# Cooperative issue scheduler: odd-step pacing of side-task matmuls, and event publication in the attention pipeline

A Trainium2 kernel in Tile, reviewed for correctness before it was run.

## The reference

~~~python
import math
import jax, jax.numpy as jnp
from jax import lax
import numpy as np
D_MODEL = 2048
BATCH = 1
SEQ = 256
DEPTH = 2
N_META = 16
BLOCK = 128
WINDOW = 128
META_PAD = BLOCK - N_META
HEAD_DIM = 64
N_Q_HEADS = 16
N_KV_HEADS = 4
Q_PER_KV = N_Q_HEADS // N_KV_HEADS
ATTN_WIDTH = N_Q_HEADS * HEAD_DIM
KV_WIDTH = N_KV_HEADS * HEAD_DIM
SSM_WIDTH = D_MODEL // 2
SSM_GROUP = 16
SSM_GROUPS = SSM_WIDTH // SSM_GROUP
SSM_STATE = 64
DT_MIN = 1e-3
DT_MAX = 1e-1
D_FF = 4 * D_MODEL
N_BUCKETS = 32
MAX_DISTANCE = 128
DN_ALPHA = (2 * DEPTH) ** 0.25
DN_BETA = (8 * DEPTH) ** -0.25
LN_EPS = 1e-5
NEG_INF = -1e30
IN_WIDTH = ATTN_WIDTH + 2 * KV_WIDTH + SSM_WIDTH + 2 * D_MODEL
SPLITS = [ATTN_WIDTH, ATTN_WIDTH + KV_WIDTH, ATTN_WIDTH + 2 * KV_WIDTH,
          ATTN_WIDTH + 2 * KV_WIDTH + SSM_WIDTH]
kernel_name = 'hybrid_s5_swa_gated_deepnorm'
def layer_norm(x, g, b):
    xf = x.astype(jnp.float32)
    mu = jnp.mean(xf, axis=-1, keepdims=True)
    xc = xf - mu
    var = jnp.mean(xc * xc, axis=-1, keepdims=True)
    y = xc * lax.rsqrt(var + LN_EPS) * g.astype(jnp.float32) + b.astype(jnp.float32)
    return y.astype(x.dtype)
def t5_bucket(dist):
    n = jnp.maximum(dist, 0)
    max_exact = N_BUCKETS // 2
    nf = jnp.maximum(n, 1).astype(jnp.float32)
    large = max_exact + (jnp.log(nf / max_exact) / math.log(MAX_DISTANCE / max_exact)
                         * (N_BUCKETS - max_exact)).astype(jnp.int32)
    large = jnp.minimum(large, N_BUCKETS - 1)
    return jnp.where(n < max_exact, n, large)
def band_layout(n_blocks):
    blk = jnp.arange(n_blocks, dtype=jnp.int32)[:, None]
    j = jnp.arange(BLOCK, dtype=jnp.int32)[None, :]
    q_pos = blk * BLOCK + j
    k_meta = jnp.broadcast_to(j, (n_blocks, BLOCK))
    k_prev = (blk - 1) * BLOCK + j
    k_pos = jnp.concatenate([k_meta, k_prev, q_pos], axis=1)
    dist = q_pos[:, :, None] - k_pos[:, None, :]
    kp = k_pos[:, None, :]
    is_meta_seg = (jnp.arange(3 * BLOCK) < BLOCK)[None, None, :]
    meta_ok = kp >= META_PAD
    real_ok = (kp >= BLOCK) & (dist < WINDOW)
    valid = (dist >= 0) & jnp.where(is_meta_seg, meta_ok, real_ok)
    return dist, valid
def sliding_window_attention(q, k, v, attn_bias, sinks):
    b, lp, _ = q.shape
    nb = lp // BLOCK
    q = q.reshape(b, nb, BLOCK, N_KV_HEADS, Q_PER_KV, HEAD_DIM)
    def bands(t):
        t = t.reshape(b, nb, BLOCK, N_KV_HEADS, HEAD_DIM)
        meta = jnp.broadcast_to(t[:, :1], t.shape)
        prev = jnp.pad(t[:, :-1], ((0, 0), (1, 0), (0, 0), (0, 0), (0, 0)))
        return jnp.concatenate([meta, prev, t], axis=2)
    kb, vb = bands(k), bands(v)
    s = jnp.einsum('bnqkgd,bnskd->bnkgqs', q, kb).astype(jnp.float32) * (HEAD_DIM ** -0.5) + attn_bias
    sink = sinks.astype(jnp.float32).reshape(1, 1, N_KV_HEADS, Q_PER_KV, 1, 1)
    m = jnp.maximum(jnp.max(s, axis=-1, keepdims=True), sink)
    p = jnp.exp(s - m)
    p = p / (jnp.sum(p, axis=-1, keepdims=True) + jnp.exp(sink - m))
    o = jnp.einsum('bnkgqs,bnskd->bnqkgd', p.astype(vb.dtype), vb)
    return o.reshape(b, lp, ATTN_WIDTH)
def s5_mixer(u, lam_re, lam_im, log_step, b_re, b_im, c_re, c_im, d_skip, w_glu):
    bsz, L, _ = u.shape
    uf = u.astype(jnp.float32).reshape(bsz, L, SSM_GROUPS, SSM_GROUP)
    lr, li = lam_re.astype(jnp.float32), lam_im.astype(jnp.float32)
    dt = jnp.exp(log_step.astype(jnp.float32))[:, None]
    decay = jnp.exp(lr * dt)
    ar, ai = decay * jnp.cos(li * dt), decay * jnp.sin(li * dt)
    den = lr * lr + li * li
    nr, ni = ar - 1.0, ai
    zr = (nr * lr + ni * li) / den
    zi = (ni * lr - nr * li) / den
    br_, bi_ = b_re.astype(jnp.float32), b_im.astype(jnp.float32)
    bbar_re = zr[..., None] * br_ - zi[..., None] * bi_
    bbar_im = zr[..., None] * bi_ + zi[..., None] * br_
    xr = jnp.einsum('blgp,gnp->blgn', uf, bbar_re)
    xi = jnp.einsum('blgp,gnp->blgn', uf, bbar_im)
    a_r = jnp.broadcast_to(ar, (1, L) + ar.shape)
    a_i = jnp.broadcast_to(ai, (1, L) + ai.shape)
    def combine(e1, e2):
        a1r, a1i, b1r, b1i = e1
        a2r, a2i, b2r, b2i = e2
        return (a1r * a2r - a1i * a2i,
                a1r * a2i + a1i * a2r,
                a2r * b1r - a2i * b1i + b2r,
                a2r * b1i + a2i * b1r + b2i)
    _, _, hr, hi = lax.associative_scan(combine, (a_r, a_i, xr, xi), axis=1)
    y = (jnp.einsum('blgn,gpn->blgp', hr, c_re.astype(jnp.float32))
         - jnp.einsum('blgn,gpn->blgp', hi, c_im.astype(jnp.float32))
         + d_skip.astype(jnp.float32) * uf)
    y = jax.nn.gelu(y.reshape(bsz, L, SSM_WIDTH))
    y = y * jax.nn.sigmoid(y @ w_glu.astype(jnp.float32))
    return y.astype(u.dtype)
def hybrid_layer(h, attn_bias, in_proj, gate_b, sinks, lam_re, lam_im, log_step, b_re, b_im,
                 c_re, c_im, d_skip, w_glu, w_attn_up, w_ssm_up, w_out, ln_mix_g, ln_mix_b,
                 w_mlp_up, w_mlp_down, ln_mlp_g, ln_mlp_b):
    z = h @ in_proj
    q, k, v, u, g = jnp.split(z, SPLITS, axis=-1)
    gates = jax.nn.sigmoid((g + gate_b).astype(jnp.float32)).astype(h.dtype)
    g_attn, g_ssm = jnp.split(gates, 2, axis=-1)
    pad = ((0, 0), (META_PAD, 0), (0, 0))
    y_attn = sliding_window_attention(jnp.pad(q, pad), jnp.pad(k, pad), jnp.pad(v, pad),
                                      attn_bias, sinks)[:, META_PAD:]
    y_ssm = s5_mixer(u, lam_re, lam_im, log_step, b_re, b_im, c_re, c_im, d_skip, w_glu)
    mixed = (g_attn * (y_attn @ w_attn_up) + g_ssm * (y_ssm @ w_ssm_up)) @ w_out
    h = layer_norm(DN_ALPHA * h + mixed, ln_mix_g, ln_mix_b)
    f = jnp.square(jax.nn.relu(h @ w_mlp_up)) @ w_mlp_down
    return layer_norm(DN_ALPHA * h + f, ln_mlp_g, ln_mlp_b)
def setup_inputs(seed: int = 0) -> dict:
    key = jax.random.key(seed)
    ks = jax.random.split(key, 32)
    f32 = jnp.float32
    def nrm(k, shape, scale):
        return jax.random.normal(k, shape, f32) * scale
    G, N, P = SSM_GROUPS, SSM_STATE, SSM_GROUP
    n_idx = jnp.arange(N, dtype=f32)
    return {
        'x': nrm(ks[0], (BATCH, SEQ, D_MODEL), 1.0),
        'meta_tokens': nrm(ks[1], (N_META, D_MODEL), 1.0),
        'ln_emb_g': 1.0 + nrm(ks[2], (D_MODEL,), 0.02),
        'ln_emb_b': nrm(ks[3], (D_MODEL,), 0.02),
        'rel_bias': nrm(ks[4], (N_BUCKETS, N_Q_HEADS), 0.5),
        'in_proj': nrm(ks[5], (DEPTH, D_MODEL, IN_WIDTH), D_MODEL ** -0.5),
        'gate_b': nrm(ks[6], (DEPTH, 2 * D_MODEL), 0.02),
        'attn_sinks': nrm(ks[7], (DEPTH, N_Q_HEADS), 0.5),
        'ssm_lambda_re': -0.5 + nrm(ks[8], (DEPTH, G, N), 0.01),
        'ssm_lambda_im': math.pi * n_idx + nrm(ks[9], (DEPTH, G, N), 0.01),
        'ssm_log_step': jax.random.uniform(ks[10], (DEPTH, G), f32, math.log(DT_MIN), math.log(DT_MAX)),
        'ssm_b_re': nrm(ks[11], (DEPTH, G, N, P), (2 * P) ** -0.5),
        'ssm_b_im': nrm(ks[12], (DEPTH, G, N, P), (2 * P) ** -0.5),
        'ssm_c_re': nrm(ks[13], (DEPTH, G, P, N), 0.5 ** 0.5),
        'ssm_c_im': nrm(ks[14], (DEPTH, G, P, N), 0.5 ** 0.5),
        'ssm_d': nrm(ks[15], (DEPTH, G, P), 0.5),
        'ssm_w_glu': nrm(ks[16], (DEPTH, SSM_WIDTH, SSM_WIDTH), SSM_WIDTH ** -0.5),
        'w_attn_up': nrm(ks[17], (DEPTH, ATTN_WIDTH, D_MODEL), ATTN_WIDTH ** -0.5),
        'w_ssm_up': nrm(ks[18], (DEPTH, SSM_WIDTH, D_MODEL), SSM_WIDTH ** -0.5),
        'w_out': nrm(ks[19], (DEPTH, D_MODEL, D_MODEL), DN_BETA * D_MODEL ** -0.5),
        'ln_mix_g': 1.0 + nrm(ks[20], (DEPTH, D_MODEL), 0.02),
        'ln_mix_b': nrm(ks[21], (DEPTH, D_MODEL), 0.02),
        'w_mlp_up': nrm(ks[22], (DEPTH, D_MODEL, D_FF), D_MODEL ** -0.5),
        'w_mlp_down': nrm(ks[23], (DEPTH, D_FF, D_MODEL), DN_BETA * D_FF ** -0.5),
        'ln_mlp_g': 1.0 + nrm(ks[24], (DEPTH, D_MODEL), 0.02),
        'ln_mlp_b': nrm(ks[25], (DEPTH, D_MODEL), 0.02),
    }
def reference(x, meta_tokens, ln_emb_g, ln_emb_b, rel_bias, in_proj, gate_b, attn_sinks,
              ssm_lambda_re, ssm_lambda_im, ssm_log_step, ssm_b_re, ssm_b_im, ssm_c_re, ssm_c_im,
              ssm_d, ssm_w_glu, w_attn_up, w_ssm_up, w_out, ln_mix_g, ln_mix_b,
              w_mlp_up, w_mlp_down, ln_mlp_g, ln_mlp_b):
    bsz, seq, _ = x.shape
    meta = jnp.broadcast_to(meta_tokens[None].astype(x.dtype), (bsz, N_META, D_MODEL))
    h = layer_norm(jnp.concatenate([meta, x], axis=1), ln_emb_g, ln_emb_b)
    n_blocks = (seq + BLOCK) // BLOCK
    dist, valid = band_layout(n_blocks)
    bias = rel_bias.astype(jnp.float32)[t5_bucket(dist)]
    bias = bias.transpose(0, 3, 1, 2).reshape(n_blocks, N_KV_HEADS, Q_PER_KV, BLOCK, 3 * BLOCK)
    attn_bias = jnp.where(valid[:, None, None], bias, NEG_INF)
    for l in range(DEPTH):
        h = hybrid_layer(h, attn_bias, in_proj[l], gate_b[l], attn_sinks[l],
                         ssm_lambda_re[l], ssm_lambda_im[l], ssm_log_step[l],
                         ssm_b_re[l], ssm_b_im[l], ssm_c_re[l], ssm_c_im[l], ssm_d[l],
                         ssm_w_glu[l], w_attn_up[l], w_ssm_up[l], w_out[l],
                         ln_mix_g[l], ln_mix_b[l], w_mlp_up[l], w_mlp_down[l],
                         ln_mlp_g[l], ln_mlp_b[l])
    return h[:, N_META:]
_drawn_inputs = setup_inputs
def setup_inputs(seed=0):
    import zlib
    import numpy as np
    out = dict(_drawn_inputs(seed))
    spreads = {}
    factors = {'ln_emb_b': 2.702,
     'gate_b': 64.0,
     'attn_sinks': 38.423,
     'ssm_lambda_re': 200.0,
     'ssm_w_glu': 4.421,
     'rel_bias': 2.725,
     'ssm_lambda_im': 24.88,
     'ssm_log_step': 27.232,
     'ssm_b_re': 33.992,
     'ssm_b_im': 34.384,
     'ssm_c_re': 34.264,
     'ssm_c_im': 34.624}
    for name, (base, spread) in spreads.items():
        noise = np.random.default_rng([zlib.crc32(name.encode()), seed]).standard_normal(out[name].shape)
        drawn = base * np.exp(spread * noise) if base else spread * noise
        out[name] = __import__('jax').numpy.asarray(drawn.astype(out[name].dtype))
    for name, factor in factors.items():
        out[name] = (out[name] * factor).astype(out[name].dtype)
    return out
~~~

## The kernel before

This version read memory that it had not written, or went out of bounds:

~~~text
RuntimeError: Attempt to read data for sbuf tensor aw_2913_19500 (id: 2523) accessed memory that's potentially conflicting with
  - aw_2828_19045 (line 167, id: 2462)
~~~

Parts that the change does not touch are left out, as marked.

~~~python
import math
from contextlib import ExitStack
import numpy as np
import concourse.bass as bass
import concourse.tile as tile
from concourse import mybir
from concourse._compat import with_exitstack
F32 = mybir.dt.float32
F32R = mybir.dt.float32r
I32 = mybir.dt.int32
AF = mybir.ActivationFunctionType
ALU = mybir.AluOpType
AX = mybir.AxisListType
D = 2048
SEQ = 256
DEPTH = 2
N_META = 16
NT = SEQ + N_META
KT = D // 128
N_HEADS = 16
ATTN_W = 1024
SSM_W = 1024
FF = 8192
IN_W = ATTN_W + 512 + SSM_W + 2 * D
C_Q, C_K, C_V, C_U, C_GA, C_GS = 0, 1024, 1280, 1536, 2560, 4608
NA = NT // 2
ALPHA = (2 * DEPTH) ** 0.25
EPS = 1e-5
NEG = -1e30
MAGIC = 12582912.0
NR = 384
NM = 272
NCH = FF // 2 // 128
# ... lines 34 to 46 left out
W = "the next step"
# ... lines 48 to 52 left out
class Line:
    LAG = {"pe": 200.0, "act": 130.0, "dve": 130.0, "pool": 130.0, "dma": 2000.0}
    OWN = {"pe": 0.0, "act": 130.0, "dve": 130.0, "pool": 0.0, "dma": 0.0}
# ... lines 56 to 61 left out
    def seen(self, t, who, key):
        return t + self.OWN[who] if who == key else t + self.LAG[who] + (100.0 if key == "pe" else 0.0)
    def written(self, ap, key):
        r = self.of[ap.tensor.name]
        return self.seen(r[0], r[1], key)
    def issue(self, key, args, kw, took):
        ins, outs, start = [], [], self.free[key]
        for i, x in [(i, x) for i, x in enumerate(args)] + list(kw.items()):
            r = self.of.get(x.tensor.name) if isinstance(x, bass.AP) else None
            if r is None:
                continue
            start = max(start, self.seen(r[0], r[1], key) if r[0] else 0.0)
            if i in (0, "out", "accum_out"):
                outs.append(r)
                start = max(start, self.seen(r[2], r[3], key) if r[2] and r[3] != key else 0.0)
            else:
                ins.append(r)
# ... lines 79 to 85 left out
class Metered:
    FAST = ("tensor_scalar", "tensor_copy", "tensor_scalar_mul", "tensor_scalar_add", "tensor_scalar_sub", "memset")
    def __init__(self, eng, key, line):
        self.eng, self.key, self.line = eng, key, line
    def __getattr__(self, name):
        fn = getattr(self.eng, name)
        def call(*a, **k):
            out = k.get("out", a[0] if a else None)
            n = count(out)
            if self.key == "pe":
                t = n / 2.4 + 3
                if name == "matmul" and k["rhs"].dtype != F32R:
                    m = count(k["lhsT"])
                    t *= 4.0 if m > 64 else 2.6 if m > 32 else 1.45
# ... lines 100 to 114 left out
class Slots:
    def __init__(self, line, tag, n, make):
        self.line, self.tag, self.n, self.make, self.held = line, tag, n, make, {}
    def ready(self, eng):
        out = []
        for i in range(self.n):
            if i not in self.held:
                r = self.line.slots.get(f"{self.tag}{i}")
                out.append((self.line.seen(*r[2:], eng) if r and r[2] else 0.0, i))
        return sorted(out)
    def take(self, eng, name):
        i = self.ready(eng)[0][1]
        ap = self.make(f"{self.tag}{i}", f"{self.tag}{i}_{name}")
        self.line.place(ap, f"{self.tag}{i}")
        self.held[i] = ap.tensor.name
        return ap
    def free(self, ap):
        for i, x in list(self.held.items()):
            if x == ap.tensor.name:
                del self.held[i]
    def __contains__(self, ap):
        return ap.tensor.name in self.held.values()
class Builder:
    LAND, HL = 4, 3
    SLACK, EARLY = 200.0, 100.0
    BANKS, SIDE, TMPS = 6, 3, 6
    FIRST, SPLIT, LATER, TASK = range(4)
    def __init__(self, ctx, tc, a, out):
        self.tc, self.nc, self.a, self.out = tc, tc.nc, a, out
        nc = self.nc
        self.line = Line()
        self.clk = self.line.free
        self.P, self.A, self.V, self.G, self.S = (Metered(e, k, self.line) for e, k in (
            (nc.tensor, "pe"), (nc.scalar, "act"), (nc.vector, "dve"), (nc.gpsimd, "pool"), (nc.sync, "dma")))
        self.S2 = Metered(nc.scalar, "dma", self.line)
        mk = lambda n, **k: ctx.enter_context(tc.tile_pool(name=n, **k))
        self.sb = mk("sb", bufs=1)
        self.ps = mk("ps", bufs=1, space=bass.MemoryType.PSUM)
        self.dr = mk("dr", bufs=1, space=bass.MemoryType.DRAM)
        bank = lambda shape: lambda tag, name: self.ps.tile(shape, F32, name=name, tag=tag, bufs=1)
        self.banks = Slots(self.line, "bank", self.BANKS, bank([128, 512]))
        self.pair = Slots(self.line, "pair", 1, bank([128, 2, 512]))
        self.tmps = Slots(self.line, "tmp", self.TMPS, lambda tag, name: self.sb.tile([128, NT], F32, name=name, tag=tag, bufs=1))
        self.side = set()
        self.front, self.tasks, self.at, self.rank = [], [], {}, {}
        self.turns, self.alias = {}, {}
        self.dbg = lambda: 0
        self.step = self.epoch = self.waits = 0
        self.n = 0
    def t(self, tag, shape, dt=F32, bufs=1):
        self.n += 1
        tag = self.alias.get(tag, tag)
        ap = self.sb.tile(shape, dt, name=f"{tag}_{self.n}", tag=tag, bufs=bufs)
        i = self.turns[tag] = self.turns.get(tag, -1) + 1
        self.line.place(ap, (tag, i % bufs))
        return ap
    def dbl(self, i, dt=F32):
        return self.t(f"D{i}", [128, 2, NT], dt)
    def get(self, slots, eng):
        while not slots.ready(eng):
            self.force()
        self.n += 1
        return slots.take(eng, self.n)
    def tmp(self):
        return self.get(self.tmps, "act")
    def psum(self, side=False):
        p = self.get(self.banks, "pe")
        if side:
            self.side.add(p.tensor.name)
        return p
    def free(self, ap):
        self.side.discard(ap.tensor.name)
        for x in (self.banks, self.pair, self.tmps):
            x.free(ap)
    def room(self, slots, n=1, eng="pe"):
        if slots is self.banks and len(self.side) + n > self.SIDE:
            return None
        r = slots.ready(eng)
        return r[n - 1][0] if len(r) >= n else None
    def when(self, slots, eng):
        return lambda: (eng, self.room(slots, 1, eng)) if self.room(slots, 1, eng) is not None else None
    def mm(self, out, lhsT, rhs, start=True, stop=True):
        self.P.matmul(out, lhsT=lhsT, rhs=rhs, start=start, stop=stop)
    def start(self, gen, first=False):
        self.tasks.insert(0 if first else len(self.tasks), gen)
        self.at[gen], self.rank[gen] = ("dve", 0.0), (self.TASK, None)
        return gen
    def own(self, gen, rank=2, bank=None):
        self.front.append(gen)
        self.rank[gen] = rank, bank
        self.advance(gen)
    def advance(self, gen):
        try:
            c = next(gen)
            self.at[gen] = ("step", self.epoch) if isinstance(c, str) else c
        except StopIteration:
            (self.front if gen in self.front else self.tasks).remove(gen)
    def after(self, eng, *aps):
        return eng, max([self.line.seen(self.line.last, self.line.who, eng)] + [self.line.written(x, eng) for x in aps])
    def pick(self, limit, gens=None):
        free, best = self.clk, None
        for g in gens or self.front + self.tasks:
            if g.gi_running:
                continue
            c = self.at[g]
            if callable(c):
                c = c()
                if c is None:
                    continue
            eng, t = c
            if eng == "step":
                if t == self.epoch:
                    continue
                eng, t = "dve", 0.0
            t = max(t, free[eng]) if eng != "dma" else 0.0
            if limit and t > free["pe"] + (self.EARLY if eng == "pe" else self.SLACK):
                continue
            rank, bank = self.rank[g]
            if limit and eng == "pe" and rank == self.TASK and self.step % 2:
                continue
            if bank is not None and bank not in self.banks:
                rank = self.LATER
            if best is None or (t, rank) < best[:2]:
                best = t, rank, g
        return best and best[2]
    def pump(self):
        while True:
            g = self.pick(True)
            if g is None:
                return
            self.advance(g)
    def force(self):
        g = self.pick(False)
        if g:
            self.advance(g)
        else:
            self.epoch += 1
            self.waits += 1
            assert self.waits < 10000, (self.banks.held, self.pair.held, self.tmps.held, [(g.__qualname__, self.at[g]) for g in self.front + self.tasks], self.dbg())
    def drain(self, gen):
        self.rank[gen] = self.FIRST, None
        while gen in self.tasks:
            self.force()
    def play(self, lists, ev):
        at, done = [0] * len(lists), [(0.0, "dma")] * len(lists)
        self.dbg = lambda: [(n, at[n], len(x), x[at[n]][1] if at[n] < len(x) else 0) for n, x in enumerate(lists)]
        while True:
            best, left = None, False
            for n, x in enumerate(lists):
                if at[n] < len(x):
                    left = True
                    eng, need, _, _ = x[at[n]]
                    t = max(self.line.seen(*done[n], eng), self.clk[eng]) if eng != "dma" else 0.0
                    for k in need:
                        k = k() if callable(k) else ev.get(k)
                        if k is None:
                            break
                        t = max(t, self.line.seen(*k, eng) if isinstance(k, tuple) else k)
                    else:
                        if best is None or t < best[0]:
                            best = t, n, eng
            if not left:
                return
            if best is None:
                yield W
                continue
            t, n, eng = best
            yield eng, t
            f, gives = lists[n][at[n]][2:]
            f()
            done[n] = self.line.last, self.line.who
            for k in gives:
                ev[k] = done[n]
            at[n] += 1
    def run(self, steps):
        land, hl = {}, {}
        def load(i):
            if i < len(steps):
                a, b = steps[i].cols
                land[i] = self.t("wl", [128, 1024], F32, self.LAND)[:, :a * b].rearrange("p (a b) -> p a b", a=a)
                self.S.dma_start(out=land[i], in_=steps[i].w)
        def split(i):
            a, b = steps[i].cols
            hi, lo = (self.t(x, [128, 1024], F32R, self.HL)[:, :a * b].rearrange("p (a b) -> p a b", a=a) for x in ("wh", "wo"))
            w = land.pop(i)
            t = max(self.line.written(w, "act"), self.line.seen(*self.line.of[hi.tensor.name][2:], "act"))
            yield lambda: ("act", t) if i >= self.HL or (len(self.H) >= i if i else hasattr(self, "normed")) else None
            self.A.copy(hi, w)
            yield self.after("dve")
            self.V.tensor_tensor(out=lo, in0=w, in1=f32(hi), op=ALU.subtract)
            hl[i] = hi, lo
            load(i + self.LAND)
        for i in range(self.LAND):
            load(i)
        yield
        for i in range(self.HL):
            self.own(split(i), self.SPLIT if i else self.FIRST)
        for i, s in enumerate(steps):
            self.step = i
            self.epoch += 1
            if s.pre:
                s.pre()
            while True:
                try:
                    if s.need:
                        s.need()
                    if i in hl:
                        break
                except KeyError:
                    pass
                self.force()
            s.mm(*hl.pop(i))
            if i + self.HL < len(steps):
                self.own(split(i + self.HL), self.SPLIT)
            self.pump()
        while self.front:
            self.force()
        yield
    def gemm(self, w, c0, ms, nk, xs, n, evac, wide=2, r0=0, pre=None):
        steps, ms = [], list(ms)
        for g in range(0, len(ms), wide):
            group = ms[g:g + wide]
            ku = 8 // len(group)
            ps = {}
            for k0 in range(0, nk, ku):
                r, c = r0 + 128 * k0, c0 + 128 * group[0]
                src = w[r:r + 128 * ku, c:c + 128 * len(group)].rearrange("(k p) c -> p k c", p=128)
                def need(k0=k0, ku=ku):
                    for k in range(k0, k0 + ku):
                        xs(k)
                def mm(whi, wlo, k0=k0, ku=ku, ps=ps, group=group):
                    for j, m in enumerate(group):
                        if k0 == 0:
                            ps[m] = self.psum()
                        p, c = ps[m][:, :n], slice(128 * j, 128 * j + 128)
                        for i in range(ku):
                            k = k0 + i
                            hi, lo = xs(k)
                            self.mm(p, whi[:, i, c], hi, k == 0, False)
                            self.mm(p, whi[:, i, c], lo, False, False)
                            self.mm(p, wlo[:, i, c], hi, False, k == nk - 1)
                        if k == nk - 1:
                            self.own(evac(m, p), self.FIRST, p)
                steps.append(Step(src, (ku, 128 * len(group)), mm, need, pre if not steps else None))
        return steps
    def constants(self):
# ... lines 361 to 376 left out
        self.dcol = lambda l, h: c[:, 224 + 8 * l + h:225 + 8 * l + h]
        yield "pe", self.line.written(r2, "pe")
        p = self.psum(True)
        self.P.transpose(p[:, 128:240], r2[:112, :128], self.ident[:112, :112])
        self.A.copy(c[:, 128:240], p[:, 128:240])
# ... lines 382 to 387 left out
        self.S.dma_start(out=self.par_mask, in_=a["parity"])
        while self.step < 4:
            yield W
        yield "pe", self.line.written(rows, "pe")
        p = self.psum(True)
        self.P.transpose(p[:, 0:128], rows[:, :128], self.ident)
        self.A.activation(out=c[:, 0:64], in_=p[:, 0:64], func=AF.Copy, scale=0.5)
# ... lines 395 to 401 left out
    def bias_vectors(self):
# ... lines 403 to 415 left out
        for i in range(4):
            self.S.dma_start(out=self.negsink_m[32 * i:32 * i + 32], in_=bass.AP(sk.tensor, sk.offset + 4 * i, [[0, 32], [1, 4]]))
        while self.step < 4:
            yield W
        self.V.tensor_scalar_mul(self.negsink, self.negsink, -1.0)
        self.V.tensor_scalar_mul(self.negsink_m, self.negsink_m, -1.0)
        yield self.when(self.pair, "pe")
        p = self.get(self.pair, "pe")
        p0, p1 = p[:, 0], p[:, 1]
        self.mm(p0[:16, :NR], rb[:33, :16], ohf[0][:33, :NR])
# ... lines 426 to 431 left out
        self.fr_d = self.dr.tile([16, NR], F32, name="fr_d")
        self.fm_d = self.dr.tile([16, NM], F32, name="fm_d")
# ... lines 434 to 452 left out
    def exp_op(self, x, k, p, si):
        V = self.V
# ... lines 455 to 469 left out
    def s5_params(self):
# ... lines 471 to 477 left out
        M, P, N = ALU.mult, ALU.add, ALU.subtract
# ... lines 479 to 549 left out
        parf = self.par.rearrange("p a b -> p (a b)")
        t = self.line.written(q(0), "pe")
        yield lambda: ("pe", max(self.room(self.pair), t)) if self.room(self.pair) is not None else None
        p = self.get(self.pair, "pe")
        for i in range(9):
            self.P.transpose(p[:, i // 8, 64 * (i % 8):64 * (i % 8) + 64], q(i), self.ident[:64, :64])
# ... lines 556 to 613 left out
    def phase_table(self, l):
        yield from self.seeds(l, self.V)
        self.table = self.dr.tile([16, 128, 4 * NA], F32, name="turns")
# ... lines 617 to 660 left out
    def embed_put(self, k, mv, rs, nm):
        V, A, xt, rows = self.V, self.A, self.xt, self.rows
        c = k // 4
        if k % 4 == 0:
            for i in (1, 0, 2):
                n = rows[i][0]
                x = xt[i, c][:n]
                if i == 1 and c == 0:
                    yield "act", self.line.written(nm, "act")
                    A.activation(out=x, in_=x, func=AF.Identity, scale=rs[:n, i:i + 1], bias=nm[:n, i:i + 1])
# ... lines 671 to 673 left out
            self.normed = c
        room = self.when(self.banks, "pe")
        yield lambda: room() if getattr(self, "normed", -1) >= c else None
        p = self.psum()
# ... lines 678 to 686 left out
        self.H[k] = h
    def hi_lo(self, dst, src, sl, half=False):
        yield self.after("act")
        hi, lo = dst[:, 0, sl], dst[:, 1, sl]
# ... lines 691 to 699 left out
    def rsqrt(self, out, v, shape, tag):
        V = self.V
# ... lines 702 to 718 left out
    def ln_add(self, m, x):
# ... lines 720 to 722 left out
        if m == 0:
            yield self.after("pe")
            p = self.get(self.pair, "pe")
            self.mm(p[:, 0, :n], self.onemean, x)
            yield self.after("act")
# ... lines 728 to 765 left out
    def ln_end(self, s):
        V, A = self.V, self.A
        n, T0 = s["n"], s["T0"]
        if s["which"]:
            self.alias.update([x for m in range(KT) for x in ((f"H{m}", self.spare(m)), (self.spare(m), f"H{m}"))])
        yield self.after("pe")
        p = self.get(self.pair, "pe")
        self.mm(p[:, 0, :n], self.onemean, s["s1"])
        self.mm(p[:, 1, :n], self.onemean, s["s2"])
# ... lines 775 to 787 left out
    def ln_put(self, s, k):
        V, A = self.V, self.A
        x, col = s["xs"][k], self.gcol(s["which"], s["l"], k)
        g, b = self.cols[:, col:col + 1], self.cols[:, col + 32:col + 33]
        yield lambda: ("act", self.room(self.tmps, 1, "act")) if self.room(self.tmps, 3, "act") is not None else None
        u = self.tmp()[:, :s["n"]]
        A.activation(out=u, in_=s["nm"], func=AF.Identity, scale=g, bias=b)
# ... lines 795 to 825 left out
    def attention(self, l, last):
        V, A = self.V, self.A
        V_, P_, A_ = "dve", "pe", "act"
# ... lines 829 to 835 left out
        def flip_k(b):
            x["k", b] = self.psum(True)
            self.mm(x["k", b][:, :NT], self.swap, kk(b, 0))
        def put_k(b):
            A.copy(kk(b, 1), x["k", b][:, :NT])
            self.free(x["k", b])
        def flip_v():
            p = x["v"] = self.psum(True)
            for c in range(2):
                for b in range(2):
# ... lines 846 to 849 left out
        def flip_m():
            p = x["m"] = self.psum(True)
            for s in range(4):
                for b in range(2):
# ... lines 854 to 862 left out
        meta = []
        if not last:
            bm, sm, w = self.t("bm", [128, 4, 16]), self.t("smeta", [128, 4, 32]), self.t("wmeta", [128, 4, 4])
            pt, ym = self.t("ptm", [128, 128]), self.t("ymeta", [128, 8, 16])
# ... lines 867 to 872 left out
            def m_scores():
                pp = x["pp"] = [self.psum(True), self.psum(True)]
                for h in range(16):
                    i, f = h // 4, h % 4
# ... lines 877 to 883 left out
            def m_flip():
                p = x["mp"] = self.psum(True)
                self.P.transpose(p[:, :128], sm.rearrange("p a b -> p (a b)"), self.ident)
            def m_put():
                A.copy(pt, x["mp"][:, :128])
                self.free(x["mp"])
            def m_pv():
                p = x["my"] = self.psum(True)
                for h in range(16):
                    i, f = h // 4, h % 4
                    hf = 64 * (h % 2)
                    self.mm(p[hf:hf + 64, 16 * (h // 2):16 * (h // 2) + 16], vm[:, f, 64 * i:64 * i + 64], pt[:, 32 * i:32 * i + 16])
            def m_out():
                A.copy(ym.rearrange("p a b -> p (a b)"), x["my"][:, :128])
                self.free(x["my"])
            meta = [(P_, [ax(2), ("k", 0), ("k", 1)], m_scores, ["pp"]), (V_, [], lambda: m_bias(0), []), (V_, [], lambda: m_bias(1), []),
                    (V_, [], lambda: V.tensor_reduce(out=mx, in_=s16, axis=AX.X, op=ALU.max), []),
                    (V_, [], lambda: V.scalar_tensor_tensor(out=ng, in0=mx, scalar=-1.0, in1=self.negsink_m, op0=ALU.mult, op1=ALU.min), []),
                    (V_, [], lambda: V.tensor_tensor(out=s16, in0=s16, in1=fr(ng, 0, [[1, 4], [0, 16]]), op=ALU.add), []),
                    (V_, [], lambda: V.tensor_tensor(out=es, in0=ng, in1=self.negsink_m, op=ALU.subtract), []),
                    (A_, [], lambda: A.activation(out=s16, in_=s16, func=AF.Exp), []), (A_, [], lambda: A.activation(out=es, in_=es, func=AF.Exp), []),
                    (V_, [], lambda: V.tensor_reduce(out=tot, in_=s16, axis=AX.X, op=ALU.add), []),
                    (V_, [], lambda: V.tensor_tensor(out=tot, in0=tot, in1=es, op=ALU.add), []), (V_, [], lambda: V.reciprocal(tot, tot), []),
                    (V_, [], lambda: V.tensor_tensor(out=s16, in0=s16, in1=fr(tot, 0, [[1, 4], [0, 16]]), op=ALU.mult), []),
                    (P_, [ax(1)], m_flip, []), (A_, [], m_put, []), (P_, [ax(1), "m"], m_pv, []), (A_, [], m_out, ["ym"])]
        S, W4, PT, PS, PY, T, Y = {}, {}, {}, {}, {}, {}, {}
        halves = ((0, 272), (272, 416))
        def scores(b, hh):
            h = 2 * b + hh
            r = slice(64 * hh, 64 * hh + 64)
            key = kk(h // 8, (h // 4 + hh) % 2)
            p = PS[h] = self.psum(True)
            self.mm(p[:, 0:272], q(b)[r, 144:272], key[r, :])
            self.mm(p[:, 272:416], q(b)[r, 16:144], key[r, 128:272])
        def biased(b, hh, j):
# ... lines 919 to 925 left out
            if j:
                self.free(PS.pop(h))
            if hh and j:
                del bias[b]
                if b < 6:
                    bias[b + 2] = self.load_bias(b + 2)
        def below(b, i):
            w, nsk = W4[b], fr(self.negsink, 16 * l + 2 * b, [[1, 2], [0, 2]])
            g = lambda r: w[:, r, :].rearrange("p (a b) -> p a b", a=2)
# ... lines 935 to 959 left out
        def trans(b, i):
            p = PT[b, i] = self.psum(True)
            for hh in range(2):
                s = S[2 * b + hh]
# ... lines 964 to 975 left out
        def pv(b):
            t1, t2 = T.pop((b, 0)), T.pop((b, 1))
            p = PY[b] = self.psum(True)
            kv = 64 * (b // 2)
            va, vb = vab[:, 0, kv:kv + 64], vab[:, 1, kv:kv + 64]
            lrow = t2[:, 256:384]
            for c0, terms in ((0, lambda hh: ((vb, t2[:, 128 * hh:128 * hh + 128]), (vm[:, 2 * hh + 1, kv:kv + 64], lrow))),
                              (128, lambda hh: ((va, t1[:, 256 * hh:256 * hh + 128]), (vb, t1[:, 256 * hh + 128:256 * hh + 256]),
                                                (vm[:, 2 * hh, kv:kv + 64], lrow)))):
                two = [terms(0), terms(1)]
                for i in range(len(two[0])):
                    for hh in range(2):
                        x0, y0 = two[hh][i]
                        self.mm(p[64 * hh:64 * hh + 64, c0:c0 + 128], x0, y0, i == 0, i == len(two[0]) - 1)
        def high(b, i):
            if i == 0:
                Y[b] = self.t(f"D{b}", [128, 2, NT], F32R)
                A.copy(Y[b][:, 0, 16:], PY[b][:, :256])
            else:
                A.copy(Y[b][:, 0, :16], ym[:, b, :])
        def low(b, i):
            y = Y[b]
            if i == 0:
                V.tensor_tensor(out=y[:, 1, 16:], in0=PY[b][:, :256], in1=f32(y[:, 0, 16:]), op=ALU.subtract)
                self.free(PY.pop(b))
            else:
                V.tensor_tensor(out=y[:, 1, :16], in0=ym[:, b, :], in1=f32(y[:, 0, :16]), op=ALU.subtract)
            if last or i:
                self.Y[b] = y
        two = [(0, 0), (0, 1), (1, 0), (1, 1)]
        kept = lambda b: [("x", b - 2)] if b > 1 else []
        ls = [[] for _ in range(8)]
        for b in range(8):
            if not last:
                ls[0] += [(A_, ["y%d" % b, "ym"], lambda b=b: high(b, 1), []), (V_, [], lambda b=b: low(b, 1), [])]
            ls[1] += [(P_, [("k", b // 4), ax(1)] + (["x%d" % (b - 2)] if b > 1 else []), lambda b=b, hh=hh: scores(b, hh), ["ps%d%d" % (b, hh)]) for hh in range(2)]
            ls[2] += [(V_, ["ps%d%d" % (b, hh)], lambda b=b, hh=hh, j=j: biased(b, hh, j), []) for hh, j in two]
            ls[2] += [(V_, [], lambda b=b, i=i: below(b, i), ["s%d" % b]) for i in range(2)]
            ls[3] += [(A_, ["s%d" % b], lambda b=b, i=i: soft(b, i), ["e%d" % b] if i == 4 else []) for i in range(5)]
            ls[4] += [(V_, ["e%d" % b], lambda b=b, i=i: total(b, i), []) for i in range(2)]
            ls[4] += [(V_, [], lambda b=b, hh=hh, j=j: norm(b, hh, j), ["n%d" % b] if (hh, j) == (1, 2) else []) for hh in range(2) for j in range(3)]
            ls[5] += [(P_, ["n%d" % b, ax(1)], lambda b=b, i=i: trans(b, i), ["x%d" % b if i else "w%d" % b]) for i in range(2)] + [ (P_, ["t%d" % b, "v", "m", ax(1), "ps%d1" % (b | 1 if b & 2 else b)] + ([] if last else ["pp"]), lambda b=b: pv(b), ["pv%d" % b])]
            ls[6] += [(A_, ["wx"[i] + "%d" % b] + (["pv%d" % (b - 2)] if b > 1 else []), lambda b=b, i=i: probs(b, i), ["t%d" % b] if i else []) for i in range(2)]
            ls[7] += [(A_, ["pv%d" % b], lambda b=b: high(b, 0), ["y%d" % b]), (V_, [], lambda b=b: low(b, 0), [])]
        yield from self.play([first, copies] + ls + [meta], ev)
    def s5(self, l, last):
        nc, V, A, a = self.nc, self.V, self.A, self.a
        a0 = 8 if last else 0
        na = NA - a0
        par = self.par
        coef = lambda i, h: 64 * i + 32 * l + 4 * h
        U = lambda h: self.U[h][:, 0, :].rearrange("p (b a) -> p b a", b=2)
        X = lambda h: self.U[h][:, 1, :].rearrange("p (q a) -> p q a", q=2)
        ev, st = {}, {h: {} for h in range(8)}
        sx, vx = (lambda: self.room(self.banks)), (lambda: self.room(self.pair))
        U_ = lambda h: lambda: self.UT.get(h)
        V_, P_, A_ = "dve", "pe", "act"
        def load(h):
            bt, ct = st[h]["bt0"], st[h]["ct0"] = self.t("s5b", [128, 2, 4, 16], F32, 2), self.t("s5c", [128, 2, 64], F32, 2)
            o = (l * 64 + 8 * h) * 1024
            for i, (b, c) in enumerate((("ssm_b_re", "ssm_c_re"), ("ssm_b_im", "ssm_c_im"))):
                self.S.dma_start(out=bt[:, i], in_=bass.AP(a[b].tensor, a[b].offset + o, [[16, 128], [2048, 4], [1, 16]]))
                self.S.dma_start(out=ct[:, i], in_=bass.AP(a[c].tensor, a[c].offset + o, [[64, 128], [1, 64]]))
        def prep_b(h):
            s = st[h]
            w = {}
            def mul(i, z, ri):
                def f():
                    w[i] = self.t(f"s5w{i}", [128, 2, 4, 16])
                    V.tensor_tensor(out=w[i], in0=fr(par, coef(z, h), [[64, 2], [1, 4], [0, 16]]),
                                    in1=fr(s["bt0"], 64 * ri, [[0, 2], [16, 4], [1, 16]]), op=ALU.mult)
                return f
            def put(g2, ri, x, y, op):
                def f():
# ... lines 1050 to 1052 left out
            def flip():
                tb, p = self.tb[h % 2], self.psum(True)
                s["pb"] = p
                for q in range(2):
# ... lines 1057 to 1065 left out
            first = [("L", h)] + ([("K", h - 2), ("V", 2 * h - 3)] if h > 1 else [])
            return [(V_, first if f is fs[0] else [], f, [("T", h)] if f is fs[-1] else []) for f in fs] + \
                   [(P_, [sx], flip, []), (A_, [], get, [("B", h)])]
        def prep_c(h):
# ... lines 1070 to 1075 left out
            def flip():
                p = s["p"] = self.psum(True)
                for ri in range(2):
                    self.P.transpose(p[:, 128 * ri:128 * ri + 128], s["cn"][:, ri, :], self.ident)
# ... lines 1080 to 1095 left out
            def direct():
                tb, cc = self.tb[h % 2], s["cc"]
                p = s["p"] = self.psum(True)
                for q in range(2):
                    for ri, j in ((0, 2 * q), (0, 2 * q + 1), (1, 2 * q), (1, 2 * q + 1)):
# ... lines 1101 to 1108 left out
            return [(A_, [("L", h)] + ([("Y", h - 2)] if h > 1 else []), mask, [("M", h)]), (P_, [sx], flip, []), (A_, [], get, []),
                    (P_, [sx, ("T", h)], direct, []), (A_, [], keep, [("K", h)]), (V_, [], mul(0, P_AR), []),
                    (V_, [], mul(1, P_AI), []), (V_, [], put(0, ALU.add), []), (V_, [], put(1, ALU.subtract), [("C", h)])]
        def inject(r):
            h, q = r // 2, r % 2
            def f():
                v = st[h]["v", q] = self.get(self.pair, "pe")
                bt = st[h]["bt"]
                for ri in range(2):
# ... lines 1118 to 1121 left out
        def phases(r):
# ... lines 1123 to 1137 left out
            fs = [term(jj, i) for jj in range(2) for i in range(3)]
            return [(V_, [("F", r - 2)] if r > 1 and f is fs[0] else [], f, [("E", r)] if f is fs[-1] else []) for f in fs]
        ebc = lambda e, ri: fr(e, NA * ri, [[2 * NA, 2], [0, 2], [1, NA]])
        def chain(r):
# ... lines 1142 to 1158 left out
            def scan(jj, ri):
                def f():
                    if jj == 0 and ri == 0:
                        m["g"] = self.t("D27", [128, 2, 2, NA])
                    V.tensor_tensor_scan(out=m["g"][:, jj, ri, :], data0=fr(par, coef(P_RHO, h) + 2 * q + jj, [[0, NA]]),
# ... lines 1164 to 1170 left out
            def state(i):
# ... lines 1172 to 1175 left out
                return f
            return [(V_, [("V", r), ("E", r)], turn(0), []), (V_, [], turn(1), []), (V_, [], comb(0), []), (V_, [], comb(1), [])] + \
                   [(V_, [], scan(jj, ri), []) for ri in range(2) for jj in range(2)] + \
                   [(V_, [], back(0), []), (V_, [], back(1), [("F", r)]), (V_, [("Y", h - 1)] if h else [], state(0), []), (V_, [], state(1), [("S", r)])]
        def outp(h):
            s = st[h]
            def f():
                y = s["y"] = self.psum(True)
                cc, c1, k0 = s["cc"], s["c1"], self.k0[h % 2]
                ss = [s.pop(("s", q)) for q in range(2)]
                lo = max(a0, 1)
                for j in range(4):
                    self.mm(y[32 * j:32 * j + 32, a0:NA], k0[:, 32 * j:32 * j + 32], X(h)[:, j // 2, a0:], True, False)
                for ri in range(2):
                    for j in range(4):
                        self.mm(y[32 * j:32 * j + 32, lo:NA], c1[:, ri, j, :], ss[j // 2][:, j % 2, ri, lo - 1:NA - 1], False, ri == 1)
                for ri in range(2):
                    for j in range(4):
                        self.mm(y[32 * j:32 * j + 32, NA + a0:2 * NA], cc[:, ri, j, :], ss[j // 2][:, j % 2, ri, a0:], ri == 0, ri == 1)
            return [(P_, [sx, ("S", 2 * h + 1), ("K", h), ("C", h)], f, [("Y", h)])]
        def gelu(h):
# ... lines 1197 to 1216 left out
            def f6():
                V.scalar_tensor_tensor(out=m["t"](1), in0=c(m["z"]), scalar=0.5, in1=f32(m["t"](0)), op0=ALU.mult, op1=ALU.subtract)
                self.YG[h] = m["y"]
            return [(V_, [("Y", h)], f0, []), (A_, [], f1, []), (V_, [], f2, []), (A_, [], f3, []), (V_, [], f4, []), (A_, [], f5, []), (V_, [], f6, [])]
        def loads(h):
            return [("dma", [("M", h - 2), ("T", h - 2)] if h > 1 else [], lambda: load(h), [("L", h)])]
# ... lines 1223 to 1225 left out
    def layer(self, l, prev):
# ... lines 1227 to 1261 left out
        def q_tile(b):
            if b not in self.Q:
                self.Q[b] = self.t(f"D{b}", [128, 2, NT])
            return self.Q[b]
# ... lines 1266 to 1281 left out
        def attn_go():
            while 1 not in self.VR:
                self.force()
            ctx["attn"] = self.start(self.attention(l, last), True)
        def ev_gate(store, base, gm):
            def ev(m, p):
                yield self.after("act")
                if m // 2 not in store:
                    store[m // 2] = self.t(f"{base[0]}{base[1] + m // 2}", [128, 2, NT])
                A.activation(out=store[m // 2][:, m % 2, ts], in_=p, func=AF.Tanh, bias=self.gate_b(l, gm + m), scale=0.5)
# ... lines 1292 to 1304 left out
        YS, MX, XS, HID = {}, {}, {}, {}
        def ev_glu(m, p):
# ... lines 1307 to 1315 left out
            y = self.t(f"D{m}", [128, 2, NT], F32R)
            yield from self.hi_lo(y, s, ts, True)
            self.free(s)
            YS[m] = y
# ... lines 1320 to 1322 left out
        def ev_sup(m, p):
# ... lines 1324 to 1328 left out
            x = self.t(f"D{24 + m if m < 8 else m}", [128, 2, NT], F32R)
            yield from self.hi_lo(x, s, ts, True)
            self.free(s)
            MX[m] = x
# ... lines 1333 to 1404 left out
    def residual_tok(self, XS, s, ctx):
        R = ctx["res"] = {}
# ... lines 1407 to 1423 left out
    def down_tok(self, w, l, c, hid, ctx):
        V = self.V
# ... lines 1426 to 1476 left out
    def final_norm(self, t, ctx):
        V, A = self.V, self.A
# ... lines 1479 to 1530 left out
_INS = ["x", "meta_tokens", "ln_emb_g", "ln_emb_b", "rel_bias", "in_proj", "gate_b", "attn_sinks", "ssm_lambda_re",
        "ssm_lambda_im", "ssm_log_step", "ssm_b_re", "ssm_b_im", "ssm_c_re", "ssm_c_im", "ssm_d", "ssm_w_glu", "w_attn_up",
        "w_ssm_up", "w_out", "ln_mix_g", "ln_mix_b", "w_mlp_up", "w_mlp_down", "ln_mlp_g", "ln_mlp_b"]
def kernel(**inputs):
# ... lines 1535 to 1540 left out
    aps = {n[3:]: nc.dram_tensor(n, v.shape, mybir.dt.from_np(v.dtype), kind="ExternalInput").ap() for n, v in arrays.items()}
    out = nc.dram_tensor("out_0", (1, SEQ, D), F32, kind="ExternalOutput").ap()
# ... lines 1543 to 1547 left out
~~~

## The change

The builder interleaves attention and S5 work with the main stream of weight matmuls, and side TensorE work is meant to enter only on even weight steps. The change moves that pacing rule from `pick` into `play`, so that a pipeline whose next TensorE operation is held back can still issue VectorE and ScalarE work from its other lists. A `forced` flag, set when nothing else can advance and cleared at each step, lifts the rule so that waiting always ends. The attention softmax is now released only after both statistics operations of its head pair have been issued.

~~~diff
--- before.py
+++ after.py
@@ -159,8 +159,9 @@
         self.front, self.tasks, self.at, self.rank = [], [], {}, {}
         self.turns, self.alias = {}, {}
         self.dbg = lambda: 0
         self.step = self.epoch = self.waits = 0
+        self.forced = False
         self.n = 0
     def t(self, tag, shape, dt=F32, bufs=1):
         self.n += 1
         tag = self.alias.get(tag, tag)
@@ -229,10 +230,8 @@
             t = max(t, free[eng]) if eng != "dma" else 0.0
             if limit and t > free["pe"] + (self.EARLY if eng == "pe" else self.SLACK):
                 continue
             rank, bank = self.rank[g]
-            if limit and eng == "pe" and rank == self.TASK and self.step % 2:
-                continue
             if bank is not None and bank not in self.banks:
                 rank = self.LATER
             if best is None or (t, rank) < best[:2]:
                 best = t, rank, g
@@ -249,8 +248,9 @@
             self.advance(g)
         else:
             self.epoch += 1
             self.waits += 1
+            self.forced = True
             assert self.waits < 10000, (self.banks.held, self.pair.held, self.tmps.held, [(g.__qualname__, self.at[g]) for g in self.front + self.tasks], self.dbg())
     def drain(self, gen):
         self.rank[gen] = self.FIRST, None
         while gen in self.tasks:
@@ -263,8 +263,10 @@
             for n, x in enumerate(lists):
                 if at[n] < len(x):
                     left = True
                     eng, need, _, _ = x[at[n]]
+                    if eng == "pe" and self.step % 2 and not self.forced:
+                        continue
                     t = max(self.line.seen(*done[n], eng), self.clk[eng]) if eng != "dma" else 0.0
                     for k in need:
                         k = k() if callable(k) else ev.get(k)
                         if k is None:
@@ -311,8 +313,9 @@
             self.own(split(i), self.SPLIT if i else self.FIRST)
         for i, s in enumerate(steps):
             self.step = i
             self.epoch += 1
+            self.forced = False
             if s.pre:
                 s.pre()
             while True:
                 try:
@@ -1009,9 +1012,9 @@
             if not last:
                 ls[0] += [(A_, ["y%d" % b, "ym"], lambda b=b: high(b, 1), []), (V_, [], lambda b=b: low(b, 1), [])]
             ls[1] += [(P_, [("k", b // 4), ax(1)] + (["x%d" % (b - 2)] if b > 1 else []), lambda b=b, hh=hh: scores(b, hh), ["ps%d%d" % (b, hh)]) for hh in range(2)]
             ls[2] += [(V_, ["ps%d%d" % (b, hh)], lambda b=b, hh=hh, j=j: biased(b, hh, j), []) for hh, j in two]
-            ls[2] += [(V_, [], lambda b=b, i=i: below(b, i), ["s%d" % b]) for i in range(2)]
+            ls[2] += [(V_, [], lambda b=b, i=i: below(b, i), ["s%d" % b] if i else []) for i in range(2)]
             ls[3] += [(A_, ["s%d" % b], lambda b=b, i=i: soft(b, i), ["e%d" % b] if i == 4 else []) for i in range(5)]
             ls[4] += [(V_, ["e%d" % b], lambda b=b, i=i: total(b, i), []) for i in range(2)]
             ls[4] += [(V_, [], lambda b=b, hh=hh, j=j: norm(b, hh, j), ["n%d" % b] if (hh, j) == (1, 2) else []) for hh in range(2) for j in range(3)]
             ls[5] += [(P_, ["n%d" % b, ax(1)], lambda b=b, i=i: trans(b, i), ["x%d" % b if i else "w%d" % b]) for i in range(2)] + [ (P_, ["t%d" % b, "v", "m", ax(1), "ps%d1" % (b | 1 if b & 2 else b)] + ([] if last else ["pp"]), lambda b=b: pv(b), ["pv%d" % b])]
~~~

## The check

The check is the build for the chip, then a run in the instruction-level simulator with its race detector on. The run must end, and the outputs must be finite and agree with the reference within bounds. The ways it can end:

A. it passes
B. a data race: two accesses to the same memory (SBUF, PSUM or DRAM) that nothing orders, a PSUM bank conflict among them
C. a semaphore race: a wait that different increments can meet, or an increment or clear that is not ordered with a wait and can change what the wait sees
D. deadlock or hang: instructions wait on each other for ever, whether the build finds the cycle, the simulator stops, or the run times out
E. NaN or inf turns up in an output or on the way
F. wrong values: finite, but they differ from the reference by more than the check allows
G. a read of memory that was never written or still holds another tile's data, or an access out of bounds
H. the build refuses the kernel: no space, an operand or instruction that the hardware rules do not allow, or a check of the builder such as low-precision accumulation
I. the chip stops the program with an error

## The review, before the run

**The old read error.** `below(b, 0)` and `below(b, 1)` both published `"s%d"`. The five `soft(b, i)` entries wait only for that key, so ScalarE could be issued after the first `below`, while part of `W4[b]` was unwritten. Those bytes still belonged to an earlier `aw` tile, which matches the message. With `["s%d" % b] if i else []` the key appears once, after all four `biased` and both `below`. No other reader is exposed: `total` waits for `e`, given only at `i == 4`; `norm` follows in the same list; `trans` waits for `n`, given only at `(1, 2)`.

**Reuse in attention, with TensorE now lagging on odd steps.**
- `scores(b)` waits for `x(b-2)`, which follows `n(b-2)`. The score and statistics tiles of `b-2` are then finished, if `S` and `aw` have two buffers each. Their allocation is not shown.
- `probs(b)` waits for `pv(b-2)`, which protects the `T` tiles at depth two.
- `Y[b]` reuses tag `D{b}` from `Q[b]`. `high(b, 0)` comes after `pv(b)`, which comes after `scores(b)`. Safe for the queries; the keys, in the second half of `Q[2]`, `Q[3]`, `Q[6]` and `Q[7]`, are protected by `pv`'s needs, `"ps%d1" % (b | 1 if b & 2 else b)` and, for `m_scores`, `"pp"`.

**Reuse in S5.** `tb[h % 2]` is guarded by `("K", h-2)`, and `bt` by `("V", 2h-3)`. Loads are guarded by `M` and `T` of `h-2`, phases in layer 0 by `F(r-2)`, state by `Y(h-1)`, and `k0` through mask's `Y(h-2)`. None of these relies on the old blocking of the whole generator.

**Liveness.** In `play`, `left = True` precedes the new `continue`, so a gated list cannot end the generator early. If only TensorE work is ready, it yields `W` and sleeps until `epoch` changes. Each step raises `epoch`; a stuck `force` raises it and sets `forced` together, so the next visit admits TensorE. `drain`, `get` and the `need` loop all go through `force`. The weights give roughly 430 steps per layer, about 860 in all. A few stuck passes per step stay well below 10000.

**PSUM banks.** There are six single-bank slots in `self.banks`, and `room` limits side use to three. Two tasks can both pass `room` and then allocate, giving four side banks beside the two of an open gemm group: six, still allocable. Side banks are freed by VectorE or ScalarE work, which the gate never blocks. `m_scores` needs two; `scores(3)` waits on `x1`, which sits behind `pv(0)` and hence `pp`, so scores cannot starve it for ever. `pv(6)` needs `ps71`, which needs `x5`, earlier in `ls[5]`: no cycle.

**Accumulation.** The `pv` groups of the two heads use partitions 0–63 and 64–127, and column ranges run one after the other. The Trainium skill's PSUM page says a first matmul clears written-bits per bank and quadrant, so these groups do not clear one another. `outp` finishes each quadrant's first column range before starting the next.

**Ungated simple tasks.** Bias vectors and parameter tasks may now use TensorE on odd steps. This makes them finish earlier and removes no wait.

**Numerics and operands.** No arithmetic, shape, dtype or access pattern changes. The earlier version stopped before the output comparison, so some numerical risk remains.

**Least trusted place.** In the non-last layer `self.Y[b]` is set by `low(b, 1)` in `ls[0]`, while `low(b, 0)` in `ls[7]` writes the larger part of the residual half. Nothing orders the two. If VectorE's clock is ahead, their times tie and the strict `t < best[0]` prefers `ls[0]`. An attention-up gemm issued at that moment would read unwritten columns. The change does not create this, but it shifts timing. It bites only if that gemm catches up with attention. The attention gate projections alone take about 32 steps, and `ctx["attn"]` is stored, apparently so it can be drained. That code is not shown.

Chances: A 70%, B 2%, C 1%, D 6%, E 1%, F 7%, G 10%, H 2%, I 1%.

Forecast: A.

## The result

The version passed the check. It also gave the right result on a Trainium2 chip.

## Why

**The statistics key.** In the version before, both entries of `ls[2]` for `below(b, 0)` and `below(b, 1)` carried `["s%d" % b]`. `play` records a key as soon as one entry that gives it has run (`ev[k] = done[n]`). The five `soft(b, i)` entries wait for that key alone, so they became eligible after the first of the two `below` entries.

Tile takes dependencies from the order in which instructions are written. A `soft` written before `below(b, 1)` cannot be made to wait for it. The earlier run refused a read of an `aw` tile whose bytes still belonged to an earlier `aw` tile, which fits this. Now `["s%d" % b] if i else []` gives the key once. It follows all four `biased` entries and both `below` entries in one list, which `play` walks in order.

The fault depended on modelled time. After `below(b, 0)` ends at time x, `below(b, 1)` is offered at the later of x + 130 (`OWN["dve"]`) and the VectorE clock. `soft` is offered at x + 130 (`LAG["dve"]`, since VectorE wrote) or later. A tie goes to the lower list, `ls[2]`, because the test is `t < best[0]`. ScalarE overtakes only when the VectorE clock stands beyond x + 130, as other work there can make it. Moving the pacing gate changes such timings but guarantees no order; the single key does.

**The other keys.** `e` is given at `i == 4`, `n` at `(1, 2)`, `t` only for the second `probs`. `x` and `w` are separate names for the two `trans`. Each is given once, by the last operation that it stands for.

**The gate.** `left = True` stands before the new `continue`. With the two in the other order, a task with only TensorE work left on an odd step would see `left` false and return early, dropping operations (not run).

**Progress.** The old rule in `pick` applied only under `limit`, so `force` ignored it. The new rule in `play` also holds under `force`, so it needs a way out. When `pick(False)` finds nothing, `force` raises `epoch` and sets `self.forced = True`. The sleeping `play` is then eligible and its TensorE entries are admitted. Without that flag, an odd step that needs side TensorE work would spin until `assert self.waits < 10000` (not run). `run` clears the flag at each step, so pacing resumes.

**Banks.** Side use can exceed `SIDE`, since a task passes `room` and allocates later. It did no harm in this run. `get` repeats `force` while no slot is ready, and the operations shown to free side banks run on VectorE or ScalarE, which the gate does not hold, though an entry such as `probs` itself waits for a TensorE key. `pick` skips a task that is running, so this loop cannot free a bank that the asking task itself must release.

**What is not settled.** The key and the gate changed together, and no run has only one of them. That the refused tile is `W4[b]` is an inference from its name and its readers.

In the non-last layer `low(b, 1)` in `ls[0]` publishes `self.Y[b]`, while `low(b, 0)` in `ls[7]` writes `y[:, 1, 16:]`. No key joins them. The pass shows that this schedule did no harm there; what keeps the two safe is that the attention-up gemm first drains `ctx["attn"]`.

## On a chip

A simulator pass does not show the chip's real timing or the PSUM state that an earlier kernel left; the Trainium skill's PSUM page says written-bits persist between kernels of one process and that colliding bank reads mostly return wrong data, usually with an error status. Here a Trainium2 run also gave the right result, which covers the run made and no other schedule. That the modelled clocks in `Line` match the chip's rests on nothing shown, but what they are shown to choose is the order in which instructions are written and, in `Slots.take`, which slot a tile gets.

## The review in hindsight

The forecast was right. The deciding step was the first one: seeing that "both published `"s%d"`", that `soft` waits for nothing else, and that the new line gives the key once. The second was checking that `left = True` precedes the gate and that a stuck `force` raises `epoch` and sets `forced` together.

The claim that part of `W4[b]` was the refused `aw` memory was stated as fact; it is an inference, though a good one. The review also did not say why the fault needed a particular timing: a tie goes to `ls[2]`, so `soft` overtakes only when the VectorE clock is ahead.

The bank count, "four side banks beside the two of an open gemm group: six", is too neat. A finished group's banks are handed to its evacuation tasks, so they may still be held when the next group starts. What meets a shortage is the `force` loop in `get`, not the sum, and that loop can free only banks that other tasks hold.

The place it trusted least, `low(b, 1)` publishing `self.Y[b]` with no key to tie it to `low(b, 0)`, is closed elsewhere: the attention-up gemm has `pre=lambda: self.drain(ctx["attn"])`, so all of attention is issued before its first matmul. Weighing it without forecasting failure was sound: the keys were not changed there, and `ctx["attn"]` is drained before that gemm.

## What to carry to other kernels

When a scheduler releases work by named events, check that each name is given once, by the last operation it stands for. A name given by two operations in turn releases readers after the first, and whether that bites depends on timing. When a pacing rule moves into a place that the forced path also passes through, look for the flag that lifts it, where it is set, and that held work still counts as work left.
